# A change to a kernel

A Trainium2 kernel in raw Bass. Each change is traced through the code before it is run; then its result is given, and at the end why.

## The inputs

From the reference program:

~~~python
D_MODEL = 2048
BATCH = 1
SEQ = 512
DEPTH = 1
GRID_W = 64
CTX_LEN = 256
MLA_HEADS = 8
MLA_NOPE = 128
MLA_ROPE = 64
MLA_QK_DIM = MLA_NOPE + MLA_ROPE
MLA_V = 128
MLA_Q_RANK = 512
MLA_KV_RANK = 256
NA_HEADS = 8
NA_HEAD_DIM = 128
NA_KH = 8
NA_KW = 16
MLA_OUT = MLA_HEADS * MLA_V
NA_WIDTH = NA_HEADS * NA_HEAD_DIM
MIX_WIDTH = MLA_OUT + NA_WIDTH
IN_MLA = MLA_Q_RANK + MLA_KV_RANK + MLA_ROPE
IN_WIDTH = IN_MLA + 3 * NA_WIDTH
N_EXPERTS = 16
EC_CAPACITY_FACTOR = 2
D_EXPERT = 1024
ROPE_THETA = 10000.0
EPS = 1e-6
Q_BLOCK = 128
N_MOD = 6
MLA_SCALE = MLA_QK_DIM ** -0.5
NA_SCALE = NA_HEAD_DIM ** -0.5
kernel_name = "hybrid_mla_natten_ec_moe_dit"
_drawn_inputs = setup_inputs
def setup_inputs(seed: int = 0) -> dict:
    key = jax.random.key(seed)
    ks = jax.random.split(key, 32)
    f32 = jnp.float32
    D = D_MODEL
    def nrm(k, shape, scale):
        return jax.random.normal(k, shape, f32) * scale
    def gain(k, shape):
        return 1.0 + 0.02 * jax.random.normal(k, shape, f32)
    return {
        "x": nrm(ks[0], (BATCH, SEQ, D), 1.0),
        "c": nrm(ks[1], (BATCH, D), 1.0),
        "ctx": nrm(ks[2], (BATCH, CTX_LEN, D), 1.0),
        "c_ctx": nrm(ks[3], (D,), 1.0),
        "w_mod": nrm(ks[4], (DEPTH, D, N_MOD * D), 0.5 * D ** -0.5),
        "b_mod": nrm(ks[5], (DEPTH, N_MOD * D), 0.01),
        "g_norm1": gain(ks[6], (DEPTH, D)),
        "w_in": nrm(ks[7], (DEPTH, D, IN_WIDTH), D ** -0.5),
        "g_qa": gain(ks[8], (DEPTH, MLA_Q_RANK)),
        "w_qb": nrm(ks[9], (DEPTH, MLA_Q_RANK, MLA_HEADS * MLA_QK_DIM), MLA_Q_RANK ** -0.5),
        "g_kva": gain(ks[10], (DEPTH, MLA_KV_RANK)),
        "w_kvb": nrm(ks[11], (DEPTH, MLA_KV_RANK, MLA_HEADS * (MLA_NOPE + MLA_V)), MLA_KV_RANK ** -0.5),
        "g_q_mla": gain(ks[12], (DEPTH, MLA_QK_DIM)),
        "g_k_mla": gain(ks[13], (DEPTH, MLA_QK_DIM)),
        "g_q_na": gain(ks[14], (DEPTH, NA_HEAD_DIM)),
        "g_k_na": gain(ks[15], (DEPTH, NA_HEAD_DIM)),
        "rpb_na": nrm(ks[16], (DEPTH, NA_HEADS, 2 * NA_KH - 1, 2 * NA_KW - 1), 0.1),
        "g_out_mla": gain(ks[17], (DEPTH, MLA_OUT)),
        "g_out_na": gain(ks[18], (DEPTH, NA_WIDTH)),
        "w_out": nrm(ks[19], (DEPTH, MIX_WIDTH, D), MIX_WIDTH ** -0.5),
        "g_norm2": gain(ks[20], (DEPTH, D)),
        "w_router": nrm(ks[21], (DEPTH, D, N_EXPERTS), D ** -0.5),
        "w_gate": nrm(ks[22], (DEPTH, N_EXPERTS, D, D_EXPERT), D ** -0.5),
        "w_up": nrm(ks[23], (DEPTH, N_EXPERTS, D, D_EXPERT), D ** -0.5),
        "w_down": nrm(ks[24], (DEPTH, N_EXPERTS, D_EXPERT, D), D_EXPERT ** -0.5),
    }
def setup_inputs(seed=0):
    import zlib
    import numpy as np
    out = dict(_drawn_inputs(seed))
    spreads = {}
    factors = {'b_mod': 3.359,
     'g_norm1': 8.0,
     'g_qa': 8.0,
     'g_kva': 8.0,
     'g_q_mla': 8.0,
     'g_k_mla': 8.0,
     'g_q_na': 8.0,
     'g_k_na': 8.0,
     'rpb_na': 8.0,
     'g_out_mla': 8.0,
     'g_out_na': 8.0,
     'g_norm2': 8.0}
    for name, (base, spread) in spreads.items():
        noise = np.random.default_rng([zlib.crc32(name.encode()), seed]).standard_normal(out[name].shape)
        drawn = base * np.exp(spread * noise) if base else spread * noise
        out[name] = __import__('jax').numpy.asarray(drawn.astype(out[name].dtype))
    for name, factor in factors.items():
        out[name] = (out[name] * factor).astype(out[name].dtype)
    return out
~~~

## The kernel

This version passes the check below. Parts that the changes do not touch are left out, as marked.

~~~python
from contextlib import ExitStack
import numpy as np
import concourse.bass as bass
from concourse import mybir
F32 = mybir.dt.float32
F32R = mybir.dt.float32r
U32 = mybir.dt.uint32
ALU = mybir.AluOpType
ACT = mybir.ActivationFunctionType
AX = mybir.AxisListType
P = 128
D = 2048
KD = D // P
SEQ = 512
CTX = 256
TOK = SEQ + CTX
LT = SEQ // P
AT = TOK // P
GRID_W = 64
ROWS = SEQ // GRID_W
HEADS = 8
NOPE = 128
ROPE = 64
# ... lines 24 to 32 left out
N_EXP = 16
# ... lines 34 to 38 left out
NB = 512
MODB = D // NB
NEG = -3.0e38
KF = F_EXP // P
PAIRS = N_EXP // 2
PRE = 10
PIECES = KD + KF
KV_N = IN_MLA - Q_RANK
KEYS_2 = TOK // 2
QKV_N = Q_RANK // P * QK + KV_RANK // P * (NOPE + VD)
SLOT_AT = [12, 4, 5, 0, 2, 6, 7, 1, 3, 8]
ACC_SLOTS = (7, 8)
FIRST_SLOTS = list(range(PRE))
SECOND_SLOTS = [a for a in FIRST_SLOTS if a != ACC_SLOTS[0]]
RING_SLOTS = [a for a in FIRST_SLOTS if a not in ACC_SLOTS]
ARENA_KB = 208
SLOT_OF_PIECE = FIRST_SLOTS + SECOND_SLOTS
while len(SLOT_OF_PIECE) < PAIRS * PIECES:
    SLOT_OF_PIECE += RING_SLOTS
SCRATCH = 2048
# ... lines 59 to 65 stand in the diff
WIN = P + 2 * HALO
NA_KEYS = SEQ + 2 * HALO
NA_CHUNKS = NA_KEYS // P + CTX // P
UNITS = 2 * LT
KQ = 4
N_BLOCKS = 6
W_KV = 4
W_NA = 8
# ... lines 74 to 93 left out
BLOCK_AT = [SLOTS.index((W_NA + 4 * b, 0)) for b in range(N_BLOCKS)]
# ... lines 95 to 115 left out
def mod_schedule():
    total = sum(slot_time(s) for s in range(MOD_FIRST, MOD_LAST))
    done, at, plan = 0, 0.0, {}
# ... lines 119 to 121 left out
        plan[s] = list(range(done, upto))
# ... lines 123 to 131 left out
MOD_GROUP = 4
# ... lines 133 to 143 left out
FIRST_A = {1: 0, 2: 2, 3: 4, 5: 7}
FIRST_B = {1: 1, 2: 3, 3: 5, 4: 6, 5: 8, 6: 9}
# ... lines 146 to 151 stand in the diff
    plan = []
    for h in range(HEADS):
        g = h + 1
        proj_a, proj_b, turns_at = (FIRST_A, FIRST_B, FIRST_TURNS) if h == 0 else (PROJ_A, PROJ_B, TURNS)
        for u in range(UNITS):
            n = UNITS * h + u
            turns = turns_at.get(u, ()) if g < HEADS else ()
# ... lines 159 to 170 left out
            if g == HEADS:
                plan.append(("early", u // EARLY, u % EARLY))
            if n >= 1:
                plan.append(("turn", (n - 1) // UNITS, (n - 1) % UNITS))
            plan.append(("exp", h, u))
            if g < HEADS and u < 2:
                plan.append((("wkv_hi", "wkv_lo")[u], g, 0))
# ... lines 178 to 185 stand in the diff
    plan += [("turn", h, last), ("out_turn", h, last - 1)] + rest[2:4]
    plan += [("pv", h, last), ("mix_low", h, last - 1)] + rest[4:]
    return plan + [("out_turn", h, last), ("mix_low", h, last)] + [(kind, 1, c) for c in range(SPLITS) for kind in ("split_hi", "split_lo")]
PLAN = attention_plan()
def first_prep(s):
    at = s - BLOCK_AT[5]
    if at < 0:
        return []
    steps = []
    if at in (2, 3):
        steps.append((("ckv_hi", "ckv_lo")[at - 2], 0, 0))
    if at in (4, 5):
# ... lines 198 to 204 left out
def out_plan():
    plan, rows = [], 0
    for n in range(8 * LT):
        plan.append(("project", n // LT, n % LT))
        for lag, kind in ((1, "x1_turn"), (2, "route")):
# ... lines 210 to 218 left out
class Arena:
    def __init__(self, tensor):
        self.tensor = tensor
    def take(self, at, *dims):
        at = int(at)
# ... lines 224 to 230 left out
def build_layer(nc, t, out):
    ctx = ExitStack()
    with ctx:
# ... lines 234 to 237 left out
        def sem(name):
            return ctx.enter_context(nc.semaphore(name))
# ... lines 240 to 246 left out
        K = 256
        arena = Arena(sb("arena", [P, ARENA_KB * K]))
        arena_at = nc.sbuf_base - 4 * ARENA_KB * K
        def own(name, at, *dims, dt=F32R):
            return nc.alloc_sbuf_tensor_at(name, [P, *dims], dt, offset=arena_at + 4 * int(at))[:]
# ... lines 252 to 272 left out
        w_lo = [own(f"wl{i}", (144.5 + 8 * i) * K, KQ * NB) for i in range(3)]
        w_hi = [own(f"wh{i}", (168.5 + 8 * i) * K, KQ * NB) for i in range(2)]
        stage = [arena.take((184.5 + 2 * i) * K, NB) for i in range(3)]
        mix_hi = own("mix_hi", 0, KD, SEQ)
        mix_lo = own("mix_lo", 32 * K, KD, SEQ)
        wo_raw = [own(f"wor{i}", (64 + 32 * i) * K, KD // 2, NB, dt=F32) for i in range(2)]
        wo_lo = [own(f"wol{i}", (64 + 32 * i) * K, KD // 2, NB) for i in range(2)]
# ... lines 280 to 287 stand in the diff
        qkv_at = (110.5 * K, 193.5 * K)
# ... lines 289 to 291 left out
        wkv_lo = [own(f"wkvl{i}", a + Q_RANK // P * QK, KV_RANK // P, NOPE + VD) for i, a in enumerate(qkv_at)]
        wkv_hi = [own(f"wkvh{i}", a * K, KV_RANK // P, NOPE + VD) for i, a in enumerate((205.5, 159))]
        na_at = (135.5 * K, 162.5 * K)
# ... lines 295 to 300 stand in the diff
        biased = arena.take(180.5 * K, WIN + CTX)
        probsT_n = arena.take(182.5 * K, 4, P)
        probsT_m = arena.take(184.5 * K, AT, P)
        o_sb = arena.take(187.5 * K, 2, VD)
# ... lines 305 to 310 stand in the diff
        junk_d = arena.take(144 * K, NB)
        lgT = arena.take(146 * K, 2, P)
        x1 = arena.take(160 * K, LT, D)
# ... lines 314 to 316 left out
        moe_row = [arena.take(16 * s * K, 2 * D) for s in SLOT_AT]
# ... lines 318 to 329 left out
        def const(name, *dims):
            at, n = CONST_AT[name]
# ... lines 332 to 339 left out
        gk_nope, gq_nope, gqn, gkn, gout = (const(n) for n in ("gk_nope", "gq_nope", "gqn", "gkn", "gout"))
        bcol, bcol2 = const("bcol"), const("bcol2")
        slot_no, token_no = const("slot_no"), const("token_no", LT, 2)
        ones = sb("ones", [P, P])
        ccol = sb("ccol", [P, 2, KD])
# ... lines 345 to 350 stand in the diff
        shift2 = modcol2[:, 0:KD]
# ... lines 352 to 355 left out
        w_router = const("cos2", KD, N_EXP)
# ... lines 357 to 360 left out
        lbrow = sb("lbrow", [1, N_EXP])
        lbias = sb("lbias", [P, N_EXP])
        logits = sb("logits", [P, LT, N_EXP])
        probs_r = sb("probs_r", [P, LT, N_EXP])
        picked_t = logits
# ... lines 366 to 383 left out
        SM = ps("SM", [P, 1024])
        SN = ps("SN", [P, 512])
        TM = ps("TM", [P, 1024])
        TN = ps("TN", [P, 512])
        MJ = ps("MJ", [P, 512])
        TR = ps("TR", [P, 512])
# ... lines 390 to 394 left out
        SM2 = [SM[:, c * NB:c * NB + KEYS_2] for c in range(2)]
        SM_KEYS = SM[:].rearrange("p (a b) -> p a b", b=NB)[:, :, 0:KEYS_2]
        MODBANK, RSTD_BANK = (POOL6[4], POOL6[5]), POOL6[3]
# ... lines 398 to 421 left out
        na_in = [sem(f"na_in{i}") for i in range(2)]
        bias_in = [sem(f"bias_in{i}") for i in range(2)]
        mj_full, mj_taken, mj_squared, m_msd, m_rsd, m_nrmd, m_rope = (
# ... lines 425 to 431 stand in the diff
            sem(n) for n in ("pv_full", "o_set", "o_free", "ot_full", "mix_high", "mix_low"))
        wo_in = [sem(f"wo_in{i}") for i in range(2)]
        wo_high, wo_low = sem("wo_high"), sem("wo_low")
# ... lines 435 to 452 stand in the diff
            sem(n) for n in ("silu_done", "act_done", "at2_full", "at2_free", "y_done"))
# ... lines 454 to 464 left out
        def wait_spilled(eng, count):
            for i in range(3):
                eng.wait_ge(spilled[i], 16 * len(range(i, count, 3)))
# ... lines 468 to 474 left out
        def moe_slot(n):
            return SLOT_OF_PIECE[n]
# ... lines 477 to 484 stand in the diff
        @block.sync
        def _(sp):
            def load_w(w):
                if w >= 3:
                    wait_used(sp, w - 3)
                if w < W_KV:
                    src = t["w_qa"][w]
                elif w < W_NA:
                    src = t["w_kv"][w - W_KV]
                else:
                    src = t["w_na"][(w - W_NA) // 4, (w - W_NA) % 4]
                n = src.shape[1]
                sp.dma_start(w_raw[w % 3][:, 0:n], src).then_inc(wr_in[w % 3], 16)
            for kq in range(4):
                sp.dma_start(xT[:, 4 * kq:4 * kq + 4, :], t["tokens_t"][kq].rearrange("p (k n) -> p k n", n=TOK)).then_inc(tok_in[kq], 16)
# ... lines 500 to 524 left out
            def load_bias(g):
                sp.dma_start(bias_w[g % 2][:], t["bias"][g].rearrange("p (t n) -> p t n", n=WIN)).then_inc(bias_in[g % 2], 16)
            def load_na(g):
# ... lines 528 to 530 left out
                sp.dma_start(na_qT[a], qT_d[g]).then_inc(s, 16)
                sp.dma_start(na_kT[a][:, HALO:HALO + SEQ], kT_d[g, :, 0:SEQ]).then_inc(s, 16)
                sp.dma_start(na_kT[a][:, NA_KEYS:NA_KEYS + CTX], kT_d[g, :, SEQ:TOK]).then_inc(s, 16)
# ... lines 534 to 536 left out
                sp.dma_start(na_v[a][0:HALO, 1 + inner, :], v_d[SEQ - HALO:SEQ, cols]).then_inc(s, 16)
                sp.dma_start(na_v[a][:, NA_CHUNKS - 2:NA_CHUNKS, :], v_d[SEQ:TOK, cols].rearrange("(c p) d -> p c d", p=P)).then_inc(s, 16)
            def load_w_out(p):
                sp.dma_start(wo_raw[p % 2], t["w_out"][p // 2, p % 2].rearrange("p (k n) -> p k n", n=NB)).then_inc(wo_in[p % 2], 16)
# ... lines 541 to 556 left out
            sp.wait_ge(tq_full, V_ACC)
            wait_spilled(sp, V_ACC - Q_ACC + AT)
# ... lines 559 to 571 stand in the diff
            sp.wait_ge(m_nrmd, AT * HEADS)
            sp.wait_ge(pv_full, UNITS * (HEADS - 1))
            load_w_out(1)
            sp.wait_ge(modrow_out, 16)
            sp.dma_start(gate1_b[:], modrow_d[0:1, :].partition_broadcast(P)).then_inc(res_in, 16)
            sp.wait_ge(m_rope, LT * HEADS)
            sp.dma_start(w_router, t["w_router"].rearrange("p (k e) -> p k e", e=N_EXP)).then_inc(router_in, 16)
            sp.dma_start(tri, t["tri"]).then_inc(router_in, 16)
            sp.wait_ge(ot_full, UNITS * HEADS)
            sp.wait_ge(o_free, UNITS * HEADS)
            sp.dma_start(x1[:], t["tokens"].rearrange("(t p) n -> p t n", p=P)).then_inc(res_in, 16)
            def moe_load(n):
                sp.dma_start(moe_row[moe_slot(n)], moe_piece(n // PIECES, n % PIECES)).then_inc(moe_in[moe_slot(n)], 16)
            sp.wait_ge(tr_free, PREP * HEADS)
# ... lines 586 to 600 left out
            for n in range(5, PRE - 1):
                moe_load(n)
# ... lines 603 to 615 stand in the diff
                cols = slice(b * NB, (b + 1) * NB)
                for tile in range(LT):
                    sp.wait_ge(acc_done, 16 * (PAIRS - 1) + LT * b + tile + 1)
# ... lines 619 to 621 left out
        def _(pe):
# ... lines 623 to 673 left out
            for tile in range(AT):
                pe.wait_ge(diag_set, tile + 1)
                dst = RSTD_BANK[:, tile * P:(tile + 1) * P] if tile < LT else TR[:, (tile - LT) * P:(tile - LT + 1) * P]
# ... lines 677 to 693 left out
            def turn(n):
# ... lines 695 to 697 left out
                if n < LT:
                    src = [norm_q[n % 2][:, i * P:(i + 1) * P] for i in range(4)]
                elif n < Q_ACC:
                    src = [norm_kv[n % 2][:, i * P:(i + 1) * P] for i in range(2)]
                else:
                    src = [na_nrm[n % 2][:, i, :] for i in range(4)]
# ... lines 704 to 788 left out
            def scores(h, u):
                n, tile, a = UNITS * h + u, u // 2, h % 2
                cols = slice(tile * P, (tile + 1) * P)
                if u == 0:
                    pe.wait_ge(tr_free, PREP * (h + 1) - 1)
# ... lines 794 to 797 left out
                if u % 2 == 0:
                    if n >= 2:
                        pe.wait_ge(exp_done, n - 1)
# ... lines 801 to 807 stand in the diff
                            half = slice(c * ROPE, (c + 1) * ROPE)
                            mm = pe.matmul(SM2[c][:, keys], m_q2T[a][half, cols], m_k2T[a][half, keys], start=False, stop=(part == 1))
                else:
                    if u == 1:
# ... lines 812 to 820 stand in the diff
                pe.wait_ge(exp_done, n + 1)
# ... lines 822 to 825 left out
                src, dst, chunks = (probs_m, TM, AT) if u % 2 == 0 else (probs_n, TN, 4)
# ... lines 827 to 845 left out
            def project(p, tile, steps):
# ... lines 847 to 851 left out
                for i in steps:
                    k = (p % 2) * (KD // 2) + i
                    if tile == 0 and i % 2 == 0:
                        pe.wait_ge(wo_low, SPLITS * p + i // 2 + 1)
                    if p == 0 and i == HEADS - 1:
                        pe.wait_ge(mix_low, UNITS * i + 2 * tile + 1)
                    if p == 1 and i == HEADS - 1 and tile == 0:
                        pe.wait_ge(mix_low, UNITS * HEADS)
# ... lines 860 to 864 left out
            for kind, h, i in PLAN:
                if kind == "early":
                    if i == 0:
                        pe.wait_ge(mj_taken if h == 0 else tr_free, PREP * HEADS)
                    pe.wait_ge(mix_low, UNITS * i + 2 * h + 1)
# ... lines 870 to 882 left out
            def turn_x1(nb, tile):
# ... lines 884 to 889 left out
                for i in range(4):
                    k = 4 * nb + i
                    mm = pe.transpose(TR[:, i * P:(i + 1) * P], x1[:, tile, k * P:(k + 1) * P], ident[:])
                mm.then_inc(xt_full, 1)
            def route(nb, tile):
# ... lines 895 to 901 stand in the diff
                                   start=(r == 0), stop=(nb == MODB - 1), skip_group_check=True)
# ... lines 903 to 910 left out
            def keep_clock(n):
                for i in range(n):
                    pe.matmul(TM[:, NB:NB + P], ident[:], ones[:], start=True, stop=True)
            def shift_part():
                pe.wait_ge(router_in, 32)
                pe.wait_ge(route_set, 2)
# ... lines 917 to 926 stand in the diff
                if tile >= 2:
                    pe.wait_ge(at_free, tile - 1)
                pe.transpose(AFF[tile % 2][0:N_EXP, 0:P], probs_r[:, tile, 0:N_EXP], ident[:]).then_inc(at_full, 1)
            for kind, a, tile in OUT_PLAN:
# ... lines 931 to 952 left out
                elif kind == "soft" and tile >= 2:
# ... lines 954 to 956 left out
            turn_aff(LT - 2)
# ... lines 958 to 975 stand in the diff
                    pe.wait_ge(member_set, 1)
# ... lines 977 to 979 left out
                if k >= KD // 2:
                    if k == KD // 2:
                        pe.wait_ge(rows_set, 1)
                    at = (k - KD // 2) * P
                    pe.transpose((TR, MJ)[k % 2][:, 0:P], rows_0[:, at:at + P], ident[:]).then_inc(xt2_full, 1)
# ... lines 985 to 989 left out
            def gather(pair, q):
# ... lines 991 to 996 left out
                dst = (TR, MJ)[q % 2]
# ... lines 998 to 1030 left out
            def spread(pair, b, lo, hi):
# ... lines 1032 to 1035 left out
                for tile in range(lo, hi):
# ... lines 1037 to 1039 left out
                    rows, dst = memberT[:, tile * P:(tile + 1) * P], (SN, TN)[m % 2][:]
                    pe.matmul(dst, rows, y_hi[b % 2], start=True, stop=False)
                    pe.matmul(dst, rows, y_lo[b % 2], start=False, stop=True).then_inc(add_full, 1)
            GU = [SM[:, 0:512], SM[:, 512:1024], TM[:, 0:512], TM[:, 512:1024]]
            def gate_up(pair, k):
                n = PIECES * pair + k
                pe.wait_ge(moe_in[moe_slot(n)], moe_count(n))
                w = moe_w[moe_slot(n)]
                for b in range(4):
                    if pair and k == 0:
                        pe.wait_ge(y_done, 4 * pair - 3 + b)
                    for e in range(2):
# ... lines 1052 to 1059 stand in the diff
                    pe.wait_ge(acc_done, 16 * (PAIRS - 1))
                if j >= 2:
                    pe.wait_ge(gate2_set, j - 1)
# ... lines 1063 to 1074 stand in the diff
                    for i in range(4):
                        f = 4 * q + i
                        mm = pe.transpose(SN[:, i * P:(i + 1) * P] if q == 0 else TN[:, i * P:(i + 1) * P],
                                          act_on[pair][:, f * P:(f + 1) * P], ident[:])
# ... lines 1079 to 1086 stand in the diff
                for j in range(4):
                    f = 4 * (i % 2) + j
# ... lines 1089 to 1091 left out
                mm.then_inc(moe_used, 1)
# ... lines 1093 to 1129 left out
        def _(sc):
# ... lines 1131 to 1185 left out
            def turned(n):
# ... lines 1187 to 1196 left out
                else:
# ... lines 1198 to 1203 left out
                    gain, dst = (gqn, qT_d) if b < 2 else (gkn, kT_d)
# ... lines 1205 to 1342 left out
            for kind, a, tile in OUT_PLAN:
# ... lines 1344 to 1348 left out
                if (kind, a) == ("route", MODB - 1):
                    sc.wait_ge(x1_add, LT * (2 * MODB - 1) + tile + 1)
                    sc.dma_start(x1_block(MODB - 1, tile), x1[:, tile, D - NB:D]).then_inc(x1_out, 16)
# ... lines 1352 to 1361 left out
            for pair in range(PAIRS):
# ... lines 1363 to 1367 left out
                if pair == PAIRS - 1:
                    for j in range(MODB):
                        sc.wait_ge(sum_gated, 2 * LT * (j + 1))
# ... lines 1371 to 1377 stand in the diff
                    sc.activation(act_on[pair][:, b * NB:(b + 1) * NB], SM[:, b * NB:(b + 1) * NB], ACT.Silu).then_inc(silu_done, 1)
                for b in range(3):
                    high_rows(pair, b)
            high_rows(PAIRS - 1, 3)
        @block.gpsimd
        def _(po):
            po.memset(ones[:], 1.0).then_inc(filled, 1)
# ... lines 1385 to 1392 left out
            def rotate(dst, rows, tile, scratch, done, n0, twice=False):
                half = ROPE // 2
                po.tensor_tensor(scratch[:, 0, :], rows, cos2[:, tile, :], ALU.mult).then_inc(done, 1)
                po.tensor_tensor(scratch[:, 1, 0:half], rows[:, half:ROPE], sin2[:, tile, 0:half], ALU.mult).then_inc(done, 1)
                po.tensor_tensor(scratch[:, 1, half:ROPE], rows[:, 0:half], sin2[:, tile, half:ROPE], ALU.mult).then_inc(done, 1)
# ... lines 1398 to 1451 left out
            def pads(a):
                po.memset(na_kT[a][:, 0:HALO], 0.0).then_inc(pads_set, 1)
                po.memset(na_kT[a][:, HALO + SEQ:NA_KEYS], 0.0).then_inc(pads_set, 1)
# ... lines 1455 to 1457 left out
                po.memset(na_v[a][HALO:P, SEQ // P, :], 0.0).then_inc(pads_set, 1)
                po.wait_ge(pads_set, PADS * a + 4)
            po.wait_ge(const_in, 16)
            for s in range(S_FROM, S_TO):
# ... lines 1462 to 1470 left out
                    pads(0)
# ... lines 1472 to 1482 stand in the diff
            root(g_ms, g_rs, g_rsd, 2 * LT)
            for tile in range(LT):
                one = slice(tile, tile + 1)
                po.wait_ge(e_sumd, tile + 1)
                po.tensor_scalar(e_ms[:, one], e_sum[:, one], 1.0 / D, EPS, ALU.mult, ALU.add).then_inc(e_msd, 1)
# ... lines 1488 to 1499 left out
        def _(ve):
# ... lines 1501 to 1611 left out
            def take_sums(q):
# ... lines 1613 to 1615 left out
                ve.tensor_copy(modrow[:], MJ[:]).then_inc(mc_free, 1)
            def take_turned_sums(q):
                ve.wait_ge(mc_full, mod_sums_at(q) + 1)
                at = MOD_GROUP * (MOD_GROUP * q - MODB)
# ... lines 1620 to 1623 left out
            def low_latents():
                ve.wait_ge(kv_high, 1)
                ve.tensor_tensor(ckv_lo, ckvT, ckv_hi.bitcast(F32), ALU.subtract).then_inc(kv_low, 1)
            def low_wkv(g):
                ve.wait_ge(kv_high, g + 2)
                ve.tensor_tensor(wkv_lo[g % 2], wkv[g % 2], wkv_hi[g % 2].bitcast(F32), ALU.subtract).then_inc(kv_low, 1)
            def norm_prep(g, i):
                ve.wait_ge(m_rsd, PREP * g + i + 1)
                ve.wait_ge(mj_taken, PREP * g + i + 1)
# ... lines 1633 to 1635 left out
                ve.tensor_scalar(both, kpe_rot[:, i - LT, :].unsqueeze(1).broadcast_to([P, 2, ROPE]), one, None,
                                 ALU.mult).then_inc(m_nrmd, 1)
# ... lines 1638 to 1653 stand in the diff
                for table, gain in ((cos2, gq_b[:, NOPE:QK]), (sin2[:, :, 0:half], gq_b[:, NOPE + half:QK]),
                                    (sin2[:, :, half:ROPE], gq_b[:, NOPE:NOPE + half])):
# ... lines 1656 to 1767 left out
            def take_logits(tile):
# ... lines 1769 to 1771 left out
                ve.tensor_copy(lgT[:, tile % 2, :], MJ[:, tile * P:(tile + 1) * P]).then_inc(lg_take, 1)
# ... lines 1773 to 1790 left out
            def take_aff(tile):
                n = P // ROWS
                ve.wait_ge(at_full, tile + 1)
                dst = affT[0:N_EXP, :].rearrange("e (r c) -> e c r", c=GRID_W)[:, n * tile:n * tile + n, :]
                ve.tensor_copy(dst, AFF[tile % 2][0:N_EXP, 0:P].rearrange("e (c r) -> e c r", r=ROWS)).then_inc(at_free, 1)
# ... lines 1796 to 1804 left out
            for kind, a, tile in OUT_PLAN:
# ... lines 1806 to 1816 stand in the diff
                    if (a, tile) == (2 * MODB - 1, LT - 1):
                        last_squares()
# ... lines 1819 to 1825 stand in the diff
                    if tile < LT - 1:
# ... lines 1827 to 1837 left out
            for r in range(CAP // 8):
                eight = slice(8 * r, 8 * r + 8)
# ... lines 1840 to 1842 left out
                ve.wait_ge(top_step, 2 * r + 1)
# ... lines 1844 to 1857 stand in the diff
                    ve.wait_ge(mt_full, pair)
                ve.tensor_tensor(member.rearrange("p t (e s) -> p t e s", s=CAP),
                                 slot_no.unsqueeze(1).unsqueeze(1).broadcast_to([P, LT, 2, CAP]),
                                 slot_t[:, :, 2 * pair:2 * pair + 2].unsqueeze(3).broadcast_to([P, LT, 2, CAP]),
                                 ALU.is_equal).then_inc(member_set, 1)
            def members_ahead():
                ve.wait_ge(e_rsd, 2 * LT)
                ve.tensor_copy(token_no[:, :, 1], e_rs).then_inc(idx_set, 1)
                ve.tensor_tensor(member_1.rearrange("p t (e s) -> p t e s", s=CAP),
                                 slot_no.unsqueeze(1).unsqueeze(1).broadcast_to([P, LT, 2, CAP]),
                                 slot_t[:, :, 2:4].unsqueeze(3).broadcast_to([P, LT, 2, CAP]),
                                 ALU.is_equal).then_inc(member_set, 1)
            def take_index(pair):
                ve.wait_ge(idx_full, pair + 1)
                ve.tensor_copy(rows_rs[pair], SN[:, 1:2])
                ve.tensor_copy(rows_idx[pair], SN[:, 0:1]).then_inc(idx_set, 1)
# ... lines 1874 to 1877 left out
            def take_xsT(pair, q):
                ve.wait_ge(xt2_full, KD + 4 * (pair - 1) + q + 1)
                src = (TR, MJ)[q % 2]
# ... lines 1881 to 1884 left out
            def take_rows(pair):
                ve.wait_ge(ix_full, pair + 1)
                for e in range(2):
                    rows = slice(64 * e, 64 * e + CAP)
                    ve.tensor_copy(g_now[rows, pair % 2:pair % 2 + 1], TR[rows, 2 * pair + e:2 * pair + e + 1]).then_inc(pay_set, 1)
            def scaled_rows(pair, b):
                ve.wait_ge(moe_used, PIECES * pair + KD + 2 * b + 2)
                src = (SM, TM)[b // 2][:, (b % 2) * NB:(b % 2 + 1) * NB]
# ... lines 1893 to 1900 left out
            def accumulate(pair, b, lo, hi):
                cols = slice(b * NB, (b + 1) * NB)
                for tile in range(lo, hi):
                    m = 16 * pair + LT * b + tile
                    src, dst = (SN, TN)[m % 2][:], acc[tile][:, cols]
                    ve.wait_ge(add_full, m + 1)
                    if pair == 0:
                        ve.tensor_copy(dst, src).then_inc(acc_done, 1)
                    else:
                        ve.wait_ge(acc_done, m - 15)
                        ve.tensor_tensor(dst, dst, src, ALU.add).then_inc(acc_done, 1)
            def gate_sum(j):
# ... lines 1913 to 1917 left out
                for tile in range(LT):
                    dst, done = acc[tile][:, cols], 2 * (LT * j + tile)
                    ve.wait_ge(acc_done, 16 * (PAIRS - 2) + LT * j + tile + 1)
                    ve.tensor_tensor(dst, dst, (SN, TN)[j % 2][:], ALU.mult).then_inc(sum_gated, 1)
                    ve.wait_ge(sum_gated, done + 1)
                    ve.scalar_tensor_tensor(dst, x1[:, tile, cols], e_inv[:, tile:tile + 1], dst, ALU.mult, ALU.add).then_inc(sum_gated, 1)
# ... lines 1924 to 1935 left out
            for pair in range(PAIRS):
# ... lines 1937 to 1942 left out
                if more:
# ... lines 1944 to 1949 stand in the diff
                    ve.wait_ge(at2_full, 2 * pair + q + 1)
                    ve.tensor_copy(actT[:, 4 * q:4 * q + 4, :], (SN, TN)[q][:].rearrange("p (a b) -> p a b", b=P)).then_inc(at2_free, 1)
# ... lines 1952 to 1984 left out
CONST_AT = {}
# ... lines 1986 to 2070 left out
~~~

## The check

Each version is built for the chip and then run in the instruction-level simulator with its race detector on. The run must end, and the outputs must be finite and agree with the reference within bounds. A version can fail by a data race, a semaphore race, a deadlock, NaN or inf, wrong values, a read of memory that it has not written, or a refusal by the build. The simulator fills memory that was never written with NaN and refuses most reads of bytes that still belong to an earlier tile.

## Change 1, to the kernel above

~~~diff
--- before.py
+++ after.py
@@ -59,7 +59,6 @@
 HALF = D // 2
 assert ROWS == NA_KH and P % ROWS == 0
 MOD_RING = 6
-BY_HALVES = 4
 MOD_K = KD // (2 * MODB)
 W_AHEAD = {0: 1, 2: 2, 4: 3}
 HALO = NA_KW // 2 * ROWS
@@ -146,6 +145,8 @@
 FIRST_TURNS = {2: (0, 1), 3: (2, 3), 4: (4, 5), 5: (6,), 6: (7, 8), 7: (9,)}
 PREP = LT + AT
 SPLITS = 4
+NA_SPLIT = {3: 0, 4: 1, 5: 2}
+NA_PASSES = range(1, HEADS - 2)
 PADS = 4
 EARLY = HEADS - 1
 def attention_plan():
@@ -178,8 +179,11 @@
             plan += [("prep_turn", g, i) for i in turns[1:]]
             if n >= 2:
                 plan.append(("out_turn", (n - 2) // UNITS, (n - 2) % UNITS))
-            if h == 2 and u <= SPLITS:
-                plan += [("split_lo", 0, u - 1)] * (u > 0) + [("split_hi", 0, u)] * (u < SPLITS)
+            if g in NA_PASSES and u in NA_SPLIT:
+                plan.append(("na_split", g, NA_SPLIT[u]))
+            at = n - UNITS * 6 - SPLITS
+            if 0 <= at <= SPLITS:
+                plan += [("split_lo", 0, at - 1)] * (at > 0) + [("split_hi", 0, at)] * (at < SPLITS)
     h, last = HEADS - 1, UNITS - 1
     rest = [("early", n // EARLY, n % EARLY) for n in range(UNITS, 2 * EARLY)]
     plan += [("mix_low", h, last - 2), ("pv", h, last - 1)] + rest[0:2]
@@ -280,8 +284,10 @@
         wo_hi = [own(f"woh{i}", (80 + 32 * i) * K, KD // 2, NB) for i in range(2)]
         m_at = (96 * K, 144.5 * K)
         m_qT = [arena.take(a, SEQ) for a in m_at]
+        q_hi = [own(f"q_hi{i}", a, SEQ) for i, a in enumerate(m_at)]
         m_q2T = [arena.take(a + 2 * K, SEQ) for a in m_at]
         m_kT = [arena.take(a + 4 * K, TOK) for a in m_at]
+        k_hi = [own(f"k_hi{i}", a + 4 * K, TOK) for i, a in enumerate(m_at)]
         m_k2T = [arena.take(a + 7 * K, KEYS_2) for a in m_at]
         m_kv = [arena.take(a + 8.5 * K, AT, NOPE + VD) for a in m_at]
         m_v = [a[:, :, NOPE:NOPE + VD] for a in m_kv]
@@ -295,6 +301,8 @@
         na_qT = [arena.take(a, SEQ) for a in na_at]
         na_kT = [arena.take(a + 2 * K, NA_KEYS + CTX) for a in na_at]
         na_v = [arena.take(a + 5.5 * K, NA_CHUNKS, NA_D) for a in na_at]
+        na_k_hi, na_k_lo = ([own(f"na_k{x}{i}", (64 + 7 * i + at) * K, NA_KEYS + CTX) for i in range(2)] for x, at in (("h", 0), ("l", 3.5)))
+        na_q_hi, na_q_lo = ([own(f"na_q{x}{i}", a * K, SEQ) for i, a in enumerate(at)] for x, at in (("h", (78, 90)), ("l", (92, 94))))
         bias_w = [arena.take(a * K, LT, WIN) for a in (116, 171.5)]
         probs_m = arena.take(175.5 * K, TOK)
         probs_n = arena.take(178.5 * K, WIN + CTX)
@@ -305,6 +313,11 @@
         junk_c = arena.take(188.5 * K, VD)
         m_nrm = arena.take(190.5 * K, 3, NOPE + 2 * ROPE)
         junk_m = arena.take(198.5 * K, QK)
+        q_lo = {g: own(f"q_lo{g}", (80 + 5 * (g % 2)) * K, SEQ) for g in range(1, HEADS - 2)}
+        k_lo = {g: [own(f"k_lo{g}_{c}", (82 + 5 * (g % 2) + 1.5 * c) * K, KEYS_2) for c in range(2)] for g in range(1, HEADS - 2)}
+        q_lo[HEADS - 2] = own("q_lo_6", 14 * K, SEQ)
+        k_lo[HEADS - 2] = [own("k_lo_6a", 30 * K, KEYS_2), own("k_lo_6b", 46 * K, KEYS_2)]
+        k_lo[HEADS - 1] = [own("k_lo_7a", 161 * K, KEYS_2), own("k_lo_7b", 189 * K, KEYS_2)]
         gate1_b = arena.take(128 * K, D)
         gated = [arena.take((136 + 2 * i) * K, NB) for i in range(2)]
         x1T = [arena.take((140 + 2 * i) * K, 4, P) for i in range(2)]
@@ -345,6 +358,7 @@
         cexp = sb("cexp", [P, 2, KD])
         csil = sb("csil", [P, KD, 32])
         memberT = nc.alloc_sbuf_tensor_at("memberT", [P, SEQ], F32R, offset=nc.sbuf_base - 4 * KD * 32)[:]
+        q_lo[HEADS - 1] = nc.alloc_sbuf_tensor_at("q_lo_7", [P, SEQ], F32R, offset=nc.sbuf_base - 4 * KD * 32)[:]
         mul1 = sb("mul1", [P, KD, 2])
         modcol2 = sb("modcol2", [P, 2 * KD])
         mul2 = sb("mul2", [P, KD])
@@ -425,7 +439,7 @@
             sem(n) for n in ("mj_full", "mj_taken", "mj_squared", "m_msd", "m_rsd", "m_nrmd", "m_rope"))
         tr_full, tr_free = sem("tr_full"), sem("tr_free")
         gains_set = sem("gains_set")
-        kv_high, kv_low = sem("kv_high"), sem("kv_low")
+        kv_high, kv_low, nope_high, na_part = sem("kv_high"), sem("kv_low"), sem("nope_high"), sem("na_part")
         s_full, mx_part, mx_done, exp_done = sem("s_full"), sem("mx_part"), sem("mx_done"), sem("exp_done")
         t_full, pt_a, pt_d, rinv_done = sem("t_full"), sem("pt_a"), sem("pt_d"), sem("rinv_done")
         pv_full, o_set, o_free, ot_full, mix_high, mix_low = (
@@ -435,18 +449,16 @@
         g_rsd = sem("g_rsd")
         res_in, router_in = sem("res_in"), sem("router_in")
         y_full, y_free, x1_add = sem("y_full"), sem("y_free"), sem("x1_add")
-        route_set, lb_full, lb_set = sem("route_set"), sem("lb_full"), sem("lb_set")
+        route_set, few_full, few_set = sem("route_set"), sem("few_full"), sem("few_set")
         xt_full, xt_free, lg_part, lg_take, lg_full = (sem(n) for n in ("xt_full", "xt_free", "lg_part", "lg_take", "lg_full"))
         e_sqd, e_sumd, e_msd, e_rsd = (sem(n) for n in ("e_sqd", "e_sumd", "e_msd", "e_rsd"))
         lg_step, lg_exp, lg_rec, lg_aff, at_full, at_free = (
             sem(n) for n in ("lg_step", "lg_exp", "lg_rec", "lg_aff", "at_full", "at_free"))
         out_done = sem("out_done")
         top_step, x1_scaled = sem("top_step"), sem("x1_scaled")
-        pick_set, pick_full = sem("pick_set"), sem("pick_full")
         member_set, ix_full = sem("member_set"), sem("ix_full")
         moe_in = [sem(f"moe_in{i}") for i in range(PRE - 4)] + load_in
-        gate_used = sem("gate_used")
-        moe_used = sem("moe_used")
+        moe_used, blocks_done = sem("moe_used"), sem("blocks_done")
         gate2_full, gate2_set, sum_gated, pay_set = sem("gate2_full"), sem("gate2_set"), sem("sum_gated"), sem("pay_set")
         xt2_full, xt2_free = sem("xt2_full"), sem("xt2_free")
         silu_done, act_done, at2_full, at2_free, y_done = (
@@ -477,8 +489,7 @@
         def moe_before(n):
             return max(m for m in range(n) if SLOT_OF_PIECE[m] == SLOT_OF_PIECE[n])
         def moe_count(n):
-            halved = SLOT_OF_PIECE[PRE:min(n + 1, PRE + BY_HALVES)].count(SLOT_OF_PIECE[n])
-            return 16 * (SLOT_OF_PIECE[:n + 1].count(SLOT_OF_PIECE[n]) + halved + (moe_slot(n) >= PRE - 4))
+            return 16 * (SLOT_OF_PIECE[:n + 1].count(SLOT_OF_PIECE[n]) + (moe_slot(n) >= PRE - 4))
         def moe_piece(pair, i):
             return t["w_gate_up"][pair, i] if i < KD else t["w_down"][pair, i - KD]
         block = ctx.enter_context(nc.Block())
@@ -559,13 +570,14 @@
             load_na(0)
             wait_used(sp, NW - 1)
             load_bias(1)
-            load_w_out(0)
             wait_spilled(sp, N_ACC - Q_ACC)
             load_na(1)
             for g in range(2, HEADS):
                 sp.wait_ge(mj_full, PREP * (g - 1))
                 load_qkv(g)
                 sp.wait_ge(pv_full, UNITS * (g - 1))
+                if g == HEADS - 1:
+                    load_w_out(0)
                 load_bias(g)
                 load_na(g)
             sp.wait_ge(mj_full, PREP * HEADS)
@@ -603,13 +615,7 @@
             sp.wait_ge(x1_add, LT * 2 * MODB)
             sp.wait_ge(lg_part, LT * MODB)
             moe_load(PRE - 1)
-            for n in range(PRE, PRE + BY_HALVES):
-                dst, src = moe_row[moe_slot(n)], moe_piece(n // PIECES, n % PIECES)
-                sp.wait_ge(gate_used, moe_before(n) + 1)
-                sp.dma_start(dst[:, 0:D], src[:, 0:D]).then_inc(moe_in[moe_slot(n)], 16)
-                sp.wait_ge(moe_used, moe_before(n) + 1)
-                sp.dma_start(dst[:, D:2 * D], src[:, D:2 * D]).then_inc(moe_in[moe_slot(n)], 16)
-            for n in range(PRE + BY_HALVES, PAIRS * PIECES):
+            for n in range(PRE, PAIRS * PIECES):
                 sp.wait_ge(moe_used, moe_before(n) + 1)
                 moe_load(n)
             for b in range(MODB):
@@ -801,7 +807,13 @@
                     for c in range(2):
                         if u == 0 and c == 1:
                             pe.wait_ge(tr_free, PREP * (h + 1))
-                        pe.matmul(SM2[c], m_qT[a][:, cols], m_kT[a][:, c * KEYS_2:(c + 1) * KEYS_2], start=True, stop=False)
+                        keys = slice(c * KEYS_2, (c + 1) * KEYS_2)
+                        if h == 0:
+                            pe.matmul(SM2[c], m_qT[a][:, cols], m_kT[a][:, keys], start=True, stop=False)
+                        else:
+                            pe.matmul(SM2[c], q_hi[a][:, cols], k_hi[a][:, keys], start=True, stop=False)
+                            pe.matmul(SM2[c], q_hi[a][:, cols], k_lo[h][c], start=False, stop=False)
+                            pe.matmul(SM2[c], q_lo[h][:, cols], k_hi[a][:, keys], start=False, stop=False)
                     for part in range(2):
                         keys = slice(part * KEYS_2 // 2, (part + 1) * KEYS_2 // 2)
                         for c in range(2):
@@ -812,9 +824,15 @@
                         pe.wait_ge(na_in[a], 112 * (h // 2 + 1))
                     if n >= 2:
                         pe.wait_ge(mx_done, n - 1)
-                    q = na_qT[a][:, cols]
-                    pe.matmul(SN[:, 0:WIN], q, na_kT[a][:, tile * P:tile * P + WIN], start=True, stop=True)
-                    mm = pe.matmul(SN[:, WIN:WIN + CTX], q, na_kT[a][:, NA_KEYS:NA_KEYS + CTX], start=True, stop=True)
+                    if u == 1 and h in NA_PASSES:
+                        pe.wait_ge(na_part, 6 * h)
+                    for dst, keys in ((SN[:, 0:WIN], slice(tile * P, tile * P + WIN)), (SN[:, WIN:WIN + CTX], slice(NA_KEYS, NA_KEYS + CTX))):
+                        if h in NA_PASSES:
+                            pe.matmul(dst, na_q_hi[a][:, cols], na_k_hi[a][:, keys], start=True, stop=False)
+                            pe.matmul(dst, na_q_hi[a][:, cols], na_k_lo[a][:, keys], start=False, stop=False)
+                            mm = pe.matmul(dst, na_q_lo[a][:, cols], na_k_hi[a][:, keys], start=False, stop=True)
+                        else:
+                            mm = pe.matmul(dst, na_qT[a][:, cols], na_kT[a][:, keys], start=True, stop=True)
                 mm.then_inc(s_full, 1)
             def turn_probs(h, u):
                 n = UNITS * h + u
@@ -895,7 +913,7 @@
                 r = LT * nb + tile
                 pe.wait_ge(xt_free, r + 1)
                 if r == 0:
-                    pe.wait_ge(lb_set, 2)
+                    pe.wait_ge(few_set, 2)
                 for i in range(4):
                     k = 4 * nb + i
                     mm = pe.matmul(MJ[32 * i:32 * i + N_EXP, tile * P:(tile + 1) * P], w_route[:, k, :], x1T[r % 2][:, i, :],
@@ -917,10 +935,10 @@
                 pe.wait_ge(y_free, 1)
                 for k in range(KD):
                     mm = pe.matmul(MJ[0:1, 128:128 + N_EXP], shift2[:, k:k + 1], w_router[:, k, :], start=(k == 0), stop=(k == KD - 1))
-                mm.then_inc(lb_full, 1)
+                mm.then_inc(few_full, 1)
             def spread_shift():
-                pe.wait_ge(lb_set, 1)
-                pe.matmul(MJ[:, 160:160 + N_EXP], ones[0:1, :], lbrow[:], start=True, stop=True).then_inc(lb_full, 1)
+                pe.wait_ge(few_set, 1)
+                pe.matmul(MJ[:, 160:160 + N_EXP], ones[0:1, :], lbrow[:], start=True, stop=True).then_inc(few_full, 1)
             def turn_aff(tile):
                 pe.wait_ge(lg_aff, tile + 1)
                 pe.wait_ge(y_free, LT * 2 * MODB - 4)
@@ -958,18 +976,18 @@
             keep_clock(7)
             turn_aff(LT - 1)
             keep_clock(56)
-            pe.wait_ge(pick_set, 1)
+            pe.wait_ge(few_set, 3)
             for tile in range(LT):
                 mm = pe.transpose(SN[:, tile * N_EXP:(tile + 1) * N_EXP], picked[:, tile * P:(tile + 1) * P], ident[0:N_EXP, 0:N_EXP])
-            mm.then_inc(pick_full, 1)
+            mm.then_inc(few_full, 1)
             keep_clock(1)
-            pe.wait_ge(pick_set, 2)
+            pe.wait_ge(few_set, 4)
             pe.wait_ge(router_in, 32)
             flat = picked_t[:].rearrange("p a b -> p (a b)")
             for i in range(LT):
                 mm = pe.matmul(TN[:, i * N_EXP:LT * N_EXP], ones[:] if i else tri[:], flat[:, 0:(LT - i) * N_EXP],
                                start=(i == 0), stop=(i == LT - 1))
-            mm.then_inc(pick_full, 1)
+            mm.then_inc(few_full, 1)
             keep_clock(4)
             def gather_first(k):
                 if k == 0:
@@ -1052,8 +1070,8 @@
                         mm = pe.matmul(GU[b][64 * e:64 * e + CAP, :], xsT[:, k, 64 * e:64 * e + CAP],
                                        w[:, 2 * (b // 2) + e, (b % 2) * NB:(b % 2 + 1) * NB],
                                        start=(k == 0), stop=(k == KD - 1))
-                    if n < BY_HALVES and b == 1:
-                        mm.then_inc(gate_used, 1)
+                    if k == KD - 1 and b in (1, 2):
+                        mm.then_inc(blocks_done, 1)
                 mm.then_inc(moe_used, 1)
             def spread_gate2(j):
                 if j == 0:
@@ -1063,12 +1081,12 @@
                 row = slice(P // MOD_GROUP * j, P // MOD_GROUP * j + 1)
                 pe.matmul((SN, TN)[j % 2][:], ones[row, :], modrow[row, :], start=True, stop=True).then_inc(gate2_full, 1)
             def turn_act(pair, more):
-                pe.wait_ge(act_done, 2 * (pair + 1))
                 if pair == 0:
                     pe.wait_ge(idx_set, 3)
                 if not more:
                     pe.wait_ge(gate2_set, MODB)
                 for q in range(2):
+                    pe.wait_ge(act_done, 2 * pair + q + 1)
                     if pair:
                         pe.wait_ge(at2_free, 2 * pair)
                         pe.wait_ge(acc_done, 16 * pair)
@@ -1079,8 +1097,8 @@
                     mm.then_inc(at2_full, 1)
             def down(pair, i):
                 n = PIECES * pair + KD + i
-                if i == 0:
-                    pe.wait_ge(at2_free, 2 * pair + 2)
+                if i < 2:
+                    pe.wait_ge(at2_free, 2 * pair + i + 1)
                 pe.wait_ge(moe_in[moe_slot(n)], moe_count(n))
                 w = moe_wd[moe_slot(n)]
                 b = i // 2
@@ -1371,7 +1389,7 @@
                         sc.copy(gate2_b[:, j * NB:(j + 1) * NB], (SN, TN)[j % 2][:]).then_inc(gate2_set, 1)
                 sc.wait_ge(mt_full, pair + 1)
                 sc.copy(memberT, MJ[:]).then_inc(mt_set, 1)
-                sc.wait_ge(moe_used, PIECES * pair + KD)
+                sc.wait_ge(blocks_done, 2 * pair + 1)
                 if pair:
                     sc.wait_ge(at2_full, 2 * pair)
                 for b in range(2):
@@ -1472,11 +1490,22 @@
                 for kind, g, i in first_prep(s):
                     if kind == "proj":
                         root_prep(g, i)
+            def split_na(g, i):
+                a, n = g % 2, 6 * (g - 1) + 2 * i
+                part = slice((i - 1) * 448, i * 448)
+                raw, hi, lo = ((na_kT[a][:, part], na_k_hi[a][:, part], na_k_lo[a][:, part]) if i else (na_qT[a], na_q_hi[a], na_q_lo[a]))
+                if i == 0:
+                    po.wait_ge(na_in[a], 112 * (g // 2 + 1))
+                po.tensor_copy(hi, raw).then_inc(na_part, 1)
+                po.wait_ge(na_part, n + 1)
+                po.tensor_tensor(lo, raw, hi.bitcast(F32), ALU.subtract).then_inc(na_part, 1)
             po.wait_ge(acc_full, N_ACC)
             pads(1)
             for kind, g, i in PLAN:
                 if kind == "proj":
                     root_prep(g, i)
+                elif kind == "na_split":
+                    split_na(g, i)
             po.wait_ge(g_rsd, 1)
             po.tensor_scalar(g_ms, g_ss, 1.0 / (HEADS * VD), EPS, ALU.mult, ALU.add).then_inc(g_rsd, 1)
             po.wait_ge(g_rsd, 2)
@@ -1638,16 +1667,30 @@
             def turned_prep(g, i):
                 a = g % 2
                 ve.wait_ge(tr_full, PREP * g + i + 1)
+                m = PREP * (g - 1) + i
                 if i < LT:
                     cols = slice(i * P, (i + 1) * P)
-                    ve.tensor_copy(m_qT[a][:, cols], TR[:, 0:P])
-                    ve.tensor_copy(m_q2T[a][:, cols], TR[:, P:2 * P]).then_inc(tr_free, 1)
+                    if g == 0:
+                        ve.tensor_copy(m_qT[a][:, cols], TR[:, 0:P])
+                        ve.tensor_copy(m_q2T[a][:, cols], TR[:, P:2 * P]).then_inc(tr_free, 1)
+                        return
+                    ve.tensor_copy(q_hi[a][:, cols], TR[:, 0:P]).then_inc(nope_high, 1)
+                    ve.tensor_copy(m_q2T[a][:, cols], TR[:, P:2 * P])
+                    ve.wait_ge(nope_high, m + 1)
+                    ve.tensor_tensor(q_lo[g][:, cols], TR[:, 0:P], q_hi[a][:, cols].bitcast(F32), ALU.subtract).then_inc(tr_free, 1)
                 else:
                     cols = slice((i - LT) * P, (i - LT + 1) * P)
                     c, at = divmod((i - LT) * P, KEYS_2)
                     half = slice(c * ROPE, (c + 1) * ROPE)
-                    ve.tensor_scalar(m_kT[a][:, cols], TR[:, 0:P], gk_nope[:, 0:1], None, ALU.mult)
-                    ve.tensor_copy(m_k2T[a][half, at:at + P], TR[half, P:2 * P]).then_inc(tr_free, 1)
+                    if g == 0:
+                        ve.tensor_scalar(m_kT[a][:, cols], TR[:, 0:P], gk_nope[:, 0:1], None, ALU.mult)
+                        ve.tensor_copy(m_k2T[a][half, at:at + P], TR[half, P:2 * P]).then_inc(tr_free, 1)
+                        return
+                    ve.tensor_scalar(k_hi[a][:, cols], TR[:, 0:P], gk_nope[:, 0:1], None, ALU.mult).then_inc(nope_high, 1)
+                    ve.tensor_copy(m_k2T[a][half, at:at + P], TR[half, P:2 * P])
+                    ve.wait_ge(nope_high, m + 1)
+                    ve.scalar_tensor_tensor(k_lo[g][c][:, at:at + P], TR[:, 0:P], gk_nope[:, 0:1], k_hi[a][:, cols].bitcast(F32),
+                                            ALU.mult, ALU.subtract).then_inc(tr_free, 1)
             def gain_tables():
                 ve.wait_ge(kpe_done, LT)
                 half = ROPE // 2
@@ -1806,11 +1849,11 @@
                 if kind == ("project" if a < 2 * MODB - 1 else "project_end"):
                     residual(a, tile)
                     if (a, tile) == (1, 0):
-                        ve.wait_ge(lb_full, 1)
-                        ve.tensor_copy(lbrow[:], MJ[0:1, 128:128 + N_EXP]).then_inc(lb_set, 1)
+                        ve.wait_ge(few_full, 1)
+                        ve.tensor_copy(lbrow[:], MJ[0:1, 128:128 + N_EXP]).then_inc(few_set, 1)
                     if (a, tile) == (1, 1):
-                        ve.wait_ge(lb_full, 2)
-                        ve.tensor_copy(lbias[:], MJ[:, 160:160 + N_EXP]).then_inc(lb_set, 1)
+                        ve.wait_ge(few_full, 2)
+                        ve.tensor_copy(lbias[:], MJ[:, 160:160 + N_EXP]).then_inc(few_set, 1)
                     if tile in (1, 2) and 1 <= a < 2 * MODB - 1:
                         for c in (2 * tile - 2, 2 * tile - 1):
                             low_w_out(a + 1, c)
@@ -1819,7 +1862,7 @@
                         square_sum(tile)
                     if a == 2 * MODB - 1 and tile >= 1:
                         if tile == 1:
-                            ve.wait_ge(lb_set, 2)
+                            ve.wait_ge(few_set, 2)
                         soft(tile - 1)
                 elif kind == "route" and a == MODB - 1:
                     take_logits(tile)
@@ -1844,14 +1887,14 @@
                 ve.match_replace(scores_e, topv[:, eight], scores_e, -1.0).then_inc(top_step, 1)
             ve.wait_ge(top_step, 2 * CAP // 8)
             ve.tensor_scalar(picked.rearrange("e (c r) -> e c r", r=ROWS), scores_e.rearrange("e (r c) -> e c r", c=GRID_W), -1.0, None,
-                             ALU.is_equal).then_inc(pick_set, 1)
-            ve.wait_ge(pick_full, 1)
-            ve.tensor_copy(picked_t[:], SN[:, 0:LT * N_EXP].rearrange("p (a b) -> p a b", b=N_EXP)).then_inc(pick_set, 1)
-            ve.wait_ge(pick_full, 2)
-            ve.wait_ge(pick_set, 2)
+                             ALU.is_equal).then_inc(few_set, 1)
+            ve.wait_ge(few_full, 3)
+            ve.tensor_copy(picked_t[:], SN[:, 0:LT * N_EXP].rearrange("p (a b) -> p a b", b=N_EXP)).then_inc(few_set, 1)
+            ve.wait_ge(few_full, 4)
+            ve.wait_ge(few_set, 4)
             ve.tensor_tensor(slot_t[:], TN[:, 0:LT * N_EXP].rearrange("p (a b) -> p a b", b=N_EXP), picked_t[:],
-                             ALU.mult).then_inc(pick_set, 1)
-            ve.wait_ge(pick_set, 3)
+                             ALU.mult).then_inc(few_set, 1)
+            ve.wait_ge(few_set, 5)
             def members(pair):
                 if pair:
                     ve.wait_ge(ix_full, pair)
@@ -1944,6 +1987,10 @@
                     members(pair + 1)
                 for b in range(2):
                     ve.wait_ge(silu_done, 2 * pair + b + 1)
+                    if b == 0:
+                        ve.wait_ge(blocks_done, 2 * pair + 2)
+                    else:
+                        ve.wait_ge(moe_used, PIECES * pair + KD)
                     cols = slice(b * NB, (b + 1) * NB)
                     ve.tensor_tensor(act_on[pair][:, cols], TM[:, cols], act_on[pair][:, cols], ALU.mult).then_inc(act_done, 1)
                 for q in range(2):
~~~

### Trace

1. Hunks in order.
 - `BY_HALVES` goes, and with it the half-row moe loads, `gate_used` and the `halved` term of `moe_count`.
 - `NA_SPLIT`, `NA_PASSES = range(1, 6)`; plan entries `na_split`; the first w_out split moves from h == 2 to n = 52..56.
 - New F32R views `q_hi`, `k_hi` (over `m_qT`, `m_kT`), `na_k_hi/lo`, `na_q_hi/lo`, `q_lo`, `k_lo`; `q_lo[7]` lies over `csil`/`memberT`.
 - Semaphores: `nope_high`, `na_part`, `blocks_done`, `few_full`, `few_set` in; `lb_*`, `pick_*`, `gate_used` out. Five for five.
 - `load_w_out(0)` moves to g == 7.
 - `scores`: three F32R passes for MLA heads 1..7 and NA heads 1..5.
 - Gate/up, silu, `turn_act` and `down` wait at a finer grain.
 - Pool `split_na`; Vector `turned_prep` writes hi and lo.

2. Places, in KB (K = 256 words). HALO = 64, so NA_KEYS + CTX = 896 words = 3.5. `na_k_hi` 64-67.5 and 71-74.5; `na_k_lo` 67.5-71 and 74.5-78; `na_q_hi` 78-80 and 90-92; `na_q_lo` 92-94 and 94-96. `q_lo`, `k_lo` even g: 80-82, 82-83.5, 83.5-85; odd g: 85-87, 87-88.5, 88.5-90. All disjoint, ending where `m_at[0]` = 96 begins. The whole range is `wo_raw[0]`/`wo_lo[0]` (64-80) and `wo_hi[0]` (80-96).

3. Does the w_out load hit live operands? At g == 7 SP first does `sp.wait_ge(pv_full, UNITS * (g - 1))` = 48, so heads 0..5 are through pv. Their scores are earlier on PE, whose matmuls finish in program order, as the Trainium skill's TensorE page states. Heads 1..5 are the only users of 64-96. `wo_hi[0]` is written by split_hi, from n = 52, behind the load. pv(5, 7) comes near n = 49-50, so SP is not held by something after n = 52. split_lo number 3 is at n = 56; the first `early` at n = 56 needs only `wo_low` 1, and step 6 needs 4 at n = 62. The order holds.

4. Were earlier readers of 64-96 finished when head 1 writes there? The old w_out DMA could land after `wait_used(sp, NW - 1)`, a PE wait. Vector's first write waits `tr_full` of g = 1, posted by PE in PLAN after the projections. Pool's waits `acc_full` N_ACC and `na_in[1]`. Covered by those; the earlier tenants' own lines are left out.

5. Head 6: `q_lo` 14-16, `k_lo` 30-31.5 and 46-47.5. These are `mix_hi` k = 7, `mix_hi` k = 15, `mix_lo` k = 7 (2 KB a row), all of head 7. Written during h = 5, last read by scores(6, 6), n = 54. Head 7's first mix rows follow its pv and out_turn on PE, n ≥ 58; the `mix_hi` writer waits for `ot_full`, and the `mix_lo` writer for `mix_high`, which follows it. Ordered.

6. Head 7: `k_lo` 161-162.5. `wkv_hi[1]` is 159-161 and `na_at[1]` is 162.5, so a gap. 189-190.5: `junk_c` ends at 189, `m_nrm` starts at 190.5, another gap. Both lie in `x1` (160-192), loaded after `ot_full` 64, hence after scores(7). The old `stage[2]` (188.5-190.5) was spilled before `wait_spilled(sp, N_ACC - Q_ACC)`, on which `load_na(1)` and so PE depend, long before h = 6. `q_lo[7]` takes csil's 512 words; modulation is scheduled in the projection slots, and `memberT` is written only after `mt_full`. Free in between, as far as printed lines show.

7. `turned_prep`: m = 10(g-1)+i. For g = 1, i = 0: `nope_high` goes to 1 and waits 1; g = 3, i = 4: m = 24, waits 25; g = 7, i = 9: m = 69, waits 70. One increment per call, so hi has landed before lo reads it. `tr_free` sits on the last Vector op, so TR is released after all three reads. Each op has one PSUM tensor (TR) and one SBUF tensor; legal. Is `k_lo` for c complete? i = 4..9 gives at = 0, 128, 256 for c = 0, then c = 1: 384 columns each.

8. PE at u = 0, c = 0 waits `PREP * (h + 1) - 1`: only i = 9, a c = 1 tile, is missing. c = 1 waits for it before its matmuls. The write after read on `q_lo[g]` against head g-2 shares the order of `q_hi[a]`, since `tr_full` for g follows scores(g-2) on PE. Rope parts add with start=False into the same bank, whose bits the first pass set over all 384 columns.

9. `split_na`: g = 1 counts 1..6, g = 3 counts 13..18, g = 5 counts 25..30; PE waits `6 * h` = 6, 18, 30. Lo waits n+1, which needs every earlier Pool increment and this copy. Columns 0:448 and 448:896 cover `na_kT`, pads included; `pads` waits its own memsets. Operands are in SBUF, so Pool can reach them.

10. Can Pool overwrite `na_k_hi[a]` while head g-2 reads it? Pool waits `na_in[a]` 112*(g//2+1) (g = 3: 224), whose loads waited `pv_full` 16, so head 1 is done. Does `load_na(g+2)` overwrite raw data Pool still reads? PE's `na_part` wait precedes head g's pv, on which that load waits. Could Pool block? For g = 5 it waits at n = 35 for loads after `pv_full` 32, and those pv precede n = 35 in the plan. The two SN groups run one after the other, so the second start clears no bit still needed. The other engines' PLAN dispatch is partly left out; whether it skips `na_split` cannot be read.

11. `few_full`: PE posts lb 1, 2, then picks 3, 4. `few_set`: Vector posts 1, 2, then 3, 4, 5. The waits are 1, 2, 3, 4 and 5 in those places; one producer each, in order.

12. MoE. `blocks_done` rises after b = 1 and b = 2 at k = 15: pair 0 gives 1, 2; pair 7 gives 15, 16. ScalarE waits 2*pair+1, both SM banks finished; in the rest of `gate_up` PE then writes only TM banks. Vector waits 2*pair+2 for TM's first bank and `moe_used` for its second. No shared bank.

13. `turn_act` q = 0 reads act_on columns 0:512 after act_done 2*pair+1, while silu b = 1 works on 512:1024. Vector's second product waits nothing from q = 0, so no cycle. `down` i = 0 uses actT 0..3 after at2_free 2*pair+1 and writes SM's first bank, read by silu b = 0 before act_done. i = 1 waits the second half, and later banks follow it. Vector still learns `moe_used` before it goes on to the later xsT copies.

14. `moe_count` for n = 10 and on is now one increment of 16 per load plus the `PRE - 4` term; each load waits `moe_used` of the slot's previous piece, which for n = 10 to 13 is stronger than the `gate_used` that their first halves waited for before.

15. Values: hi·hi + hi·lo + lo·hi loses only lo·lo; unsplit NA heads stay as they were. No fault found. The riskiest access is `load_w_out(0)` over the new operands at 64-80, closed by `pv_full` 48; next is `q_lo[7]` over csil, whose readers are partly unseen. The forecast is that the version passes.

Verdict before the run: it passes the check (chance of passing: 84 in 100).

### Result

The version passed the check. It also gave the right result on a Trainium2 chip.

## Why change 1 passed

A near version read memory that it had not written, or went out of bounds:

~~~text
RuntimeError: Attempt to read data for sbuf tensor arena (id: 6) accessed memory that's potentially conflicting with
  - na_kl1_85 (line 255, 
~~~

From that version to this one:

~~~diff
--- before.py
+++ after.py
@@ -302,8 +302,6 @@
         na_kT = [arena.take(a + 2 * K, NA_KEYS + CTX) for a in na_at]
         na_v = [arena.take(a + 5.5 * K, NA_CHUNKS, NA_D) for a in na_at]
-        na_q_lo = [own(f"na_ql{i}", a, SEQ) for i, a in enumerate(na_at)]
-        na_k_lo = [own(f"na_kl{i}", a + 2 * K, NA_KEYS + CTX) for i, a in enumerate(na_at)]
-        na_q_hi = [own(f"na_qh{i}", (64 + 5.5 * i) * K, SEQ) for i in range(2)]
-        na_k_hi = [own(f"na_kh{i}", (66 + 5.5 * i) * K, NA_KEYS + CTX) for i in range(2)]
+        na_k_hi, na_k_lo = ([own(f"na_k{x}{i}", (64 + 7 * i + at) * K, NA_KEYS + CTX) for i in range(2)] for x, at in (("h", 0), ("l", 3.5)))
+        na_q_hi, na_q_lo = ([own(f"na_q{x}{i}", a * K, SEQ) for i, a in enumerate(at)] for x, at in (("h", (78, 90)), ("l", (92, 94))))
         bias_w = [arena.take(a * K, LT, WIN) for a in (116, 171.5)]
         probs_m = arena.take(175.5 * K, TOK)
~~~

The easiest place to break was the storage of the neighbourhood operands. `load_na` refills `na_kT` for each head, but its printed key loads write only `HALO:HALO + SEQ` and `NA_KEYS:NA_KEYS + CTX`. The zero columns between come from `pads(0)` and `pads(1)`, set once through the arena name and reused by every later head of that parity.

The near version put `na_kl` at `na_at` plus 2 KB, exactly on `na_kT`. There `split_na` would take the pads over under the name `na_kl1`. The next read of them through `arena` is refused, as the message says: sbuf tensor arena, in conflict with `na_kl1`. That reader is likely the raw read in `split_na` for head 3, since no load renews those columns. The message, as far as it is printed, does not name the instruction.

The passing line `own(f"na_k{x}{i}", (64 + 7 * i + at) * K, NA_KEYS + CTX)` puts the parts at 64 to 78 KB, so the raw keys and pads keep the arena name. The rule that bytes belong to the last tensor that wrote them is inferred from the message and the checker's stated behaviour. On a chip the near version's pads would probably still hold 0 - 0 = 0 (not run). The new home is safe from w_out because `load_w_out(0)` now follows `pv_full` 48.

The trace in hindsight. The forecast was right. Steps 2 and 3 decided it: the new ranges are disjoint, and `load_w_out(0)` comes after `pv_full` 48. Step 9 noted "pads included" but did not ask under which name the once-set pads are read again, which is the fault of the near version; the disjoint homes of step 2 close it only indirectly. The recount agrees: `nope_high` 1, 25 and 70, `na_part` 6, 18 and 30, `blocks_done` 15 and 16. Steps 4, 6 and 10 rested partly on left-out lines, and step 3 guessed where pv(5, 7) falls. The pass settles, for the checker, the doubts about csil under `q_lo[7]` and about dispatch of `na_split`.

To carry over. When a split writes its low part, check whether that home covers bytes of the raw buffer that are set once and not reloaded, such as zero pads, and under which tensor name the next head reads them.
